# A change to a kernel

A Trainium2 kernel in raw Bass. Each change is traced through the code before it is run; then its result is given, and at the end why.

## The inputs

From the reference program:

~~~python
D_MODEL = 2048
BATCH = 1
SEQ = 256
DEPTH = 2
CHUNK = 64
Q_BLOCK = 128
FOX_HEAD_DIM = 128
FOX_HEADS = D_MODEL // (2 * FOX_HEAD_DIM)
FOX_WIDTH = FOX_HEADS * FOX_HEAD_DIM
CONV_CHANNELS = D_MODEL - FOX_WIDTH
CONV_WIDTH = 31
IN0_WIDTH = 3 * FOX_WIDTH + FOX_HEADS + 2 * CONV_CHANNELS
GDN_HEAD_DIM = 128
GDN_QK_HEADS = D_MODEL // GDN_HEAD_DIM
GDN_V_HEADS = 2 * GDN_QK_HEADS
GDN_QK_WIDTH = GDN_QK_HEADS * GDN_HEAD_DIM
GDN_V_WIDTH = GDN_V_HEADS * GDN_HEAD_DIM
GDN_QKV_WIDTH = 2 * GDN_QK_WIDTH + GDN_V_WIDTH
SHORT_CONV = 4
IN1_WIDTH = GDN_QKV_WIDTH + GDN_V_WIDTH + 2 * GDN_V_HEADS
D_FF = -(-8 * D_MODEL // (3 * 256)) * 256
N_EVEN = (DEPTH + 1) // 2
N_ODD = DEPTH // 2
NORM_EPS = 1e-6
kernel_name = "hybrid_fox_conformer_gdn_trunk"
~~~

The reference program's inputs, by name, type and shape:

~~~text
x: float32 [1, 256, 2048]
norm_mix0: float32 [1, 2048]
w_in0: float32 [1, 2048, 5128]
fgate_bias0: float32 [1, 8]
conv_w0: float32 [1, 31, 1024]
conv_b0: float32 [1, 1024]
conv_ln_g0: float32 [1, 1024]
conv_ln_b0: float32 [1, 1024]
w_out0: float32 [1, 2048, 2048]
norm_mix1: float32 [1, 2048]
w_in1: float32 [1, 2048, 12352]
short_conv1: float32 [1, 4, 8192]
a_log1: float32 [1, 32]
dt_bias1: float32 [1, 32]
o_norm1: float32 [1, 128]
w_out1: float32 [1, 4096, 2048]
norm_ffn: float32 [2, 2048]
w_gate: float32 [2, 2048, 5632]
w_up: float32 [2, 2048, 5632]
w_down: float32 [2, 5632, 2048]
final_norm: float32 [2048]
~~~

## The kernel

This version passes the check below. Parts that the changes do not touch are left out, as marked.

~~~python
import math
from contextlib import ExitStack
import concourse.bass as bass
from concourse import mybir
F32 = mybir.dt.float32
F32R = mybir.dt.float32r
BF16 = mybir.dt.bfloat16
ALU = mybir.AluOpType
ACT = mybir.ActivationFunctionType
AX = mybir.AxisListType
P = 128
T = 256
TT = T // P
D = 2048
KT = D // P
GW = 512
GM = GW // P
NCH = 4
# ... lines 19 to 22 left out
CT = 8
# ... lines 24 to 27 left out
SETS = 4
SQ = QK_HEADS // SETS
SV = V_HEADS // SETS
# ... lines 31 to 36 left out
class Group:
    def __init__(self, w, col, rhs, kind, kc=4, row=0, step=0, at=0, norm=None):
        self.w, self.col, self.rhs, self.kind = w, col, rhs, kind
        self.kc, self.row, self.step, self.at, self.norm = kc, row, step, at, norm
class Segment:
# ... lines 42 to 48 stand in the diff
    def __init__(self, s, i, b):
        self.s, self.i, self.b, self.g = s, i, b, s.groups[b]
        self.G = s.first + len(s.groups) * i + b
# ... lines 52 to 59 stand in the diff
    @property
    def silu(self):
        return self.count(self.s.silu, self.s.silu_of)
    @property
    def starts(self):
        return isinstance(self.i, int) and self.i == 0 and self.b == 0
def plan():
    def ffn(layer, norm):
# ... lines 68 to 72 left out
        def down(p, final=None):
            kc = 4 if p < 2 else 3
# ... lines 75 to 90 left out
    segs += [Segment("in1_first", 1, qkv(0)),
             Segment("in1", SETS - 1, z(0) + qkv(1), deltanet=True),
             Segment("in1_last", 1, z(SETS - 1) + [Group("out1", GW * n, "x", "resid", at=n) for n in range(4)],
# ... lines 94 to 104 stand in the diff
        s.resid, s.pair = resid, pair
        resid += s.n * sum(g.kind == "resid" for g in s.groups)
        if s.groups[0].kind == "gate":
            pair += s.n
    return segs
def trunk(nc, x, norm_mix0, w_in0, fgate_bias0, conv_w0, conv_b0, conv_ln_g0, conv_ln_b0, w_out0,
# ... lines 111 to 122 left out
    ctx = ExitStack()
    with ctx:
# ... lines 125 to 129 left out
        def sb(name, shape, dt=F32, at=None):
            size = 2 if dt == BF16 else 4
            for s in shape[1:]:
                size *= s
            if at is None:
                at = region((size + 31) // 32 * 32)
            return nc.alloc_sbuf_tensor_at(name, shape, dt, offset=base + at)
        base = (nc.sbuf_base + 31) // 32 * 32
        raw = sb("raw", [P, NCH, 4, GW])
        w_hi = sb("w_hi", [P, 2, 4, GW], F32R)
        w_lo = sb("w_lo", [P, 2, 4, GW], F32R)
# ... lines 141 to 143 left out
        hs = [sb(f"hs{p}", [P, KT, 2, T], F32R, at=h_at + p * 32768) for p in range(2)]
        r_at = region(KT * T * 4)
        xT = sb("xT", [P, KT, T], at=r_at)
        xn_at = region(8192)
# ... lines 148 to 154 stand in the diff
        rstd = sb("rstd", [P, T])
        ident = sb("ident", [P, P])
        ones = sb("ones", [P, P])
# ... lines 158 to 186 left out
        conv = sb("conv", [P, CT, T], at=xn_at)
# ... lines 188 to 211 left out
        gate_el = sb("gate_el", [P, 2 * TT, V_HEADS], at=slot_at[15] + 768)
        g_set = sb("g_set", [P, TT, SV])
        o_ss = sb("o_ss", [P, 2, 4])
# ... lines 215 to 231 stand in the diff
        wsm_in, wsm_hi, wsm_lo, wsm_mm = [sem(f"wsm_in{n}") for n in range(2)], sem("wsm_hi"), sem("wsm_lo"), sem("wsm_mm")
        sp_dve, sp_act = sem("sp_dve"), sem("sp_act")
        fox_pe0, fox_cp = sem("fox_pe0"), sem("fox_cp")
        glu_sig, glu_made, conv_step = sem("glu_sig"), sem("glu_made"), sem("conv_step")
        conv_start, conv_act, conv_pool = sem("conv_start"), sem("conv_act"), sem("conv_pool")
        ln_pe, ln_dve, ln_act = sem("ln_pe"), sem("ln_dve"), sem("ln_act")
        vt_pe, vt_act = sem("vt_pe"), sem("vt_act")
        fx_pe = [sem(f"fx_pe{p}") for p in range(2)]
        fx_dve = [sem(f"fx_dve{p}") for p in range(2)]
        fx_act = [sem(f"fx_act{p}") for p in range(2)]
        fx_pool = [sem(f"fx_pool{p}") for p in range(2)]
        gg_pe, gg_dve, gg_act = sem("gg_pe"), sem("gg_dve"), sem("gg_act")
        sc_step, conv_silu = sem("sc_step"), sem("conv_silu")
        l2_act, l2_pe, l2_dve, gset_ready = sem("l2_act"), sem("l2_pe"), sem("l2_dve"), sem("gset_ready")
        gd_pe = [sem(f"gd_pe{p}") for p in range(2)]
        gd_dve = [sem(f"gd_dve{p}") for p in range(2)]
        gd_act = [sem(f"gd_act{p}") for p in range(2)]
# ... lines 249 to 255 stand in the diff
            return {"x": xs, "h0": hs[0], "h1": hs[1]}[g.rhs]
        def walk(eng, visit, peel_first=True):
            before = None
            for s in segs:
                last = len(s.groups) - 1
                def round_(i, before, end):
                    for b in range(last + 1):
                        kc = s.next_kc if end and b == last else s.groups[(b + 1) % (last + 1)].kc
# ... lines 264 to 269 stand in the diff
                    round_(0, before, s.n == 1)
                if hi - lo == 1:
                    round_(lo, Place(s, lo - 1, last), lo == s.n - 1)
                elif hi > lo:
                    with eng.Fori(lo, hi) as i:
                        round_(i, Place(s, i - 1, last) if peel_first else None, False)
                if hi < s.n and s.n > lo:
                    round_(s.n - 1, Place(s, s.n - 2, last), True)
                before = Place(s, s.n - 1, last)
            return before
        def apart(pool):
            pool.sem_inc(pool_mark, 1)
        def set_of(here):
            return here.i if here.s.name == "in1" else SETS - 1
        def resid_no(here):
            return here.s.resid + (here.g.at if here.s.name == "in1_last" else here.i)
        def og_rows(j):
            return og_save[bass.ds(SV * P * j, SV * P), :].rearrange("(h p) t -> p h t", p=P)
        def rest(j, n):
            for _ in range(0 if isinstance(j, int) and j == SETS - 1 else n):
                yield
        def tick(steps, n=1):
            for _ in range(n):
                next(steps[0], None)
        def is_first(G):
            return isinstance(G, int) and G == 0
        def sync_program(sp_e):
            sp_e.dma_start(stage[:], x.rearrange("o (t p) d -> p (o t) d", p=P)).then_inc(x_in, 16)
            def load(here, before, kc):
                g, G = here.g, here.G
                w = weights[g.w]
                for c in range(NCH):
                    if not is_first(G):
                        sp_e.wait_ge(lo_ready, 8 * G + 2 * c - 6)
# ... lines 304 to 313 left out
        def pool_program(pool):
            steps = [0]
            def link(ins):
                steps[0] += 1
                ins.then_inc(const_step, 1)
                pool.wait_ge(const_step, steps[0])
# ... lines 320 to 355 left out
            for k in range(KT):
                pool.wait_ge(x_copied, k + 1)
                if k:
                    pool.wait_ge(sq_added, k)
                nc.gpsimd.tensor_tensor(sq_one[:], xT[:, k], xT[:, k], ALU.mult).then_inc(sq_made, 1)
                pool.wait_ge(sq_made, k + 1)
                nc.gpsimd.tensor_tensor(sq_acc[:], sq_acc[:], sq_one[:], ALU.add).then_inc(sq_added, 1)
            def resid_row(here, m):
                t0 = 4 * (here.g.at if here.s.name == "in1_last" else here.i)
                return xT[:, bass.ds(t0 + m, 1), :].rearrange("p a t -> p (a t)")
# ... lines 366 to 381 stand in the diff
                            nc.gpsimd.tensor_tensor(sq_one[:], row, row, ALU.mult).then_inc(sq_made, 1)
                            pool.wait_ge(sq_made, n + 1)
                            nc.gpsimd.tensor_tensor(sq_acc[:], sq_acc[:], sq_one[:], ALU.add).then_inc(sq_added, 1)
                if g.kind == "glu_gate":
                    pool.wait_ge(glu_sig, i + 1)
                    nc.gpsimd.tensor_tensor(u_pad[:, 4 * i:4 * i + 4, CONV_W - 1:], gt[:], ut[:],
                                            ALU.mult).then_inc(glu_made, 1)
# ... lines 389 to 395 stand in the diff
                    hb = hs[g.at % 2]
                    hi = hb[:, bass.ds(4 * i, 4), 0, :]
                    nc.gpsimd.tensor_copy(hi, ut[:]).then_inc(h_hi, 1)
                    pool.wait_ge(h_hi, q + 1)
                    apart(pool)
                    nc.gpsimd.tensor_tensor(hb[:, bass.ds(4 * i, 4), 1, :], ut[:], hi.bitcast(F32),
                                            ALU.subtract).then_inc(h_ready, 1)
            steps = [iter(())]
            def visit(here, before, kc):
                s, i, b, g = here.s, here.i, here.b, here.g
                if s.name == "out0" and here.starts:
                    fox_pool(pool)
                    before = None
# ... lines 409 to 412 left out
                if here.starts and g.kind == "resid" and g.norm is not None:
                    pool.wait_ge(ss_ready, g.norm)
                    pool.memset(sq_acc[:], 0.0).then_inc(sq_zeroed, 1)
                    pool.wait_ge(sq_zeroed, g.norm)
                if s.name == "down2" and s.resid < 16 and here.starts:
                    pool.wait_ge(acc_ready, 4 * s.first)
                    pool.dma_start(wsm[:], w_in1[0, :, BA_COL:BA_COL + 64]
                                   .rearrange("(k p) n -> p k n", p=P)).then_inc(wsm_in[1], 16)
                if s.deltanet:
                    if b == 0:
                        steps[0] = gdn_pool(pool, set_of(here))
                    if s.name == "in1_last" and b == 2:
                        pool.wait_ge(l2_dve, 2 * SETS)
                        pool.dma_start(qk_in[:].rearrange("p a b t -> p (a b) t"), og_rows(0)).then_inc(og_back, 16)
                    for c in range(NCH):
                        tick(steps, 6)
                        if s.name == "in1_last" and b == 2 and c == 0:
                            pool.wait_ge(og_ready, 2)
                            pool.dma_start(qk_in[:].rearrange("p a b t -> p (a b) t"), og_rows(1)).then_inc(og_back, 16)
                    if b == len(s.groups) - 1:
                        for _ in steps[0]:
                            pass
                        if s.name == "in1_last":
                            pool.dma_start(og_old[:], og_rows(2)).then_inc(og_back, 16)
            walk(pool, visit)
        def scalar_program(act):
            def split_hi(G, c, kc, h):
                act.wait_ge(raw_in[c], 16 * G + 16)
                if not (isinstance(G, int) and G == 0 and c < 2):
                    if c == 1:
                        act.wait_ge(acc_ready, 4 * G)
                    else:
# ... lines 445 to 462 stand in the diff
                    act.wait_ge(xn_ready, n + 1)
                    act_apart(act)
                    nc.scalar.activation(xs[:, bass.ds(4 * i, 4), 0, :], xn[:, 0], ACT.Copy).then_inc(xsh_ready, 1)
            def og_upper(c0, count, src):
                for c in range(c0, c0 + count):
                    k = 4 * (c % 4)
                    dst = xs if c < 4 else hs[0]
                    a = 4 * (c % 2)
                    nc.scalar.activation(dst[:, k:k + 4, 0, :], src[:, a:a + 4], ACT.Copy).then_inc(og_hi, 1)
            rows = [(norm_mix0, G_MIX0, 16), (norm_mix1, G_MIX1, 16), (norm_ffn, G_FFN0, 32),
# ... lines 473 to 489 left out
            nc.scalar.activation(vec[:], aux[0][:, 0:NVEC], ACT.Copy).then_inc(const_cp, 1)
            nc.scalar.activation(conv_w[:].rearrange("p w c -> p (w c)"), aux[1][:, 0:248], ACT.Copy).then_inc(const_cp, 1)
            nc.scalar.activation(short_w[:].rearrange("p w c -> p (w c)"), aux[2][:, 0:256], ACT.Copy).then_inc(const_cp, 1)
            nc.scalar.activation(bias[:], aux[3][:, 0:72], ACT.Copy).then_inc(const_cp, 1)
# ... lines 494 to 500 stand in the diff
                act.wait_ge(xn_ready, c + 1)
                nc.scalar.activation(xs[:, 4 * c:4 * c + 4, 0, :], xn[:, c % 2], ACT.Copy).then_inc(xsh_ready, 1)
            split_hi(0, 0, 4, 0)
            split_hi(0, 0, 4, 1)
            steps = [iter(())]
            def visit(here, before, kc):
                s, i, b, g, G = here.s, here.i, here.b, here.g, here.G
                if s.name == "out0" and here.starts:
                    post(before)
                    before = None
# ... lines 511 to 515 left out
                if s.name == "in1_last" and b == 2:
                    act.wait_ge(og_back, 16)
                    act.wait_ge(acc_ready, 4 * G)
                    og_upper(0, 2, qk_old)
                if s.name == "out1b" and here.starts:
                    for p in range(2):
                        act.wait_ge(gd_dve[p], ND * 2 * SETS)
                        act.wait_ge(gd_pe[p], NP * 2 * SETS)
                    act.wait_ge(og_back, 48)
                    og_upper(4, 2, og_old)
                    og_upper(6, 2, og)
                for c in range(NCH):
                    def split(h):
                        if c < NCH - 1:
                            split_hi(G, c + 1, g.kc, h)
                        elif kc:
                            split_hi(G + 1, 0, kc, h)
# ... lines 533 to 536 left out
                    if s.name == "in1_last" and b == 2 and c == 1:
                        act.wait_ge(og_back, 32)
# ... lines 539 to 541 left out
                    if here.starts and c == 1 and g.norm is not None and g.kind != "resid" and s.name in NORMED:
                        norm_act(act, g.norm)
                    narrow_act(act, here, c)
                    if s.name == "qkv":
                        conv_taps_act(act, 12 * i + 4 * b + c - 1)
# ... lines 547 to 553 stand in the diff
                    for _ in steps[0]:
                        pass
            walk(act, visit)
            norm_act(act, 4)
            for k in range(KT // 2):
                act.wait_ge(y_pe, k + 1)
# ... lines 560 to 575 stand in the diff
            kind = here.g.kind
# ... lines 577 to 583 stand in the diff
                for p in range(2):
                    act.wait_ge(gd_pe[p], NP * (2 * here.i + 1) + P_KT)
            dst = {"gdn_q": qk_in[:, 0], "gdn_k": qk_in[:, 1], "gdn_v0": vs[:, 0:4], "gdn_v1": vs[:, 4:8],
                   "gdn_z0": zs[:, 0:4], "gdn_z1": zs[:, 4:8]}[kind]
            src = gt if here.b in here.s.conv_of else ut
            nc.scalar.activation(dst, src[:], ACT.Silu).then_inc(conv_silu, 1)
        def norm_act(act, n):
            act.wait_ge(ss_ready, n + 1)
            nc.scalar.activation(rms[:], aux[0][:, 0:T], ACT.Sqrt, bias=eps[:, 0:1], scale=1.0 / D).then_inc(rms_ready, 1)
# ... lines 593 to 610 left out
        def small_act(act, which, n):
            act.wait_ge(wsm_in[which], 16)
            nc.scalar.activation(wsm_s[:, :, 0:n], wsm[:, :, 0:n], ACT.Copy).then_inc(wsm_hi, 1)
        def softplus_act(act, n):
            act.wait_ge(sp_dve, SPD * n + 3)
            nc.scalar.activation(sp[2][:], sp[1][:], ACT.Exp, scale=-1.0).then_inc(sp_act, 1)
            act.wait_ge(sp_dve, SPD * n + 4)
            nc.scalar.activation(sp[4][:], sp[3][:], ACT.Ln).then_inc(sp_act, 1)
        def fox_gate_act(act):
            act.wait_ge(fox_pe0, 1)
            nc.scalar.activation(ncT[:], aux[1][0:HEADS0, 0:T], ACT.Copy, scale=-math.sqrt(P)).then_inc(fox_cp, 1)
            nc.scalar.activation(cq[:].rearrange("p t h -> p (t h)"), aux[2][:, 0:16], ACT.Copy).then_inc(fox_cp, 1)
        def ln_act_steps(act):
            for h in range(HEADS0):
                if h == HEADS0 // 2:
                    act.wait_ge(ln_dve, 1)
                    nc.scalar.activation(u_sq[:], conv[:], ACT.Square).then_inc(ln_act, 1)
                act.wait_ge(vt_pe, h + 1)
                nc.scalar.activation(v_tok[:, h], aux[2 + h % 2][:, 0:T], ACT.Copy).then_inc(vt_act, 1)
            act.wait_ge(ln_pe, 2)
            nc.scalar.activation(rms[:], aux[1][:, 0:T], ACT.Sqrt, bias=eps[:, 0:1], scale=1.0 / 1024).then_inc(ln_act, 1)
# ... lines 632 to 668 left out
        def gdn_act(act, j):
# ... lines 670 to 675 left out
            for n in range(4):
                q = n < 2
                nc.scalar.activation(qk_sq[:, n // 2, 2 * (n % 2):2 * (n % 2) + 2, :].rearrange("p a t -> p (a t)"),
                                     aux[n][:], ACT.Ln, bias=eps[:, 1:2] if q else eps[:, 0:1],
                                     scale=float(P) if q else 1.0).then_inc(l2_act, 1)
# ... lines 681 to 690 left out
        def gdn_act_steps(act, j, u):
# ... lines 692 to 701 left out
            for p in range(2):
# ... lines 703 to 705 left out
                nc.scalar.activation(flat(slot[p][3][:]), aux[2 * p + 1][:], ACT.Copy).then_inc(gd_act[p], 1)
# ... lines 707 to 709 left out
            for lv in range(1, LEVELS):
                for p in range(2):
                    act.wait_ge(gd_pe[p], NP * n + P_LV(lv, 0))
                    nc.scalar.activation(flat(slot[p][2][:]), aux[2 * p][:], ACT.Copy).then_inc(gd_act[p], 1)
# ... lines 714 to 716 left out
                if lv < LEVELS - 1:
                    for p in range(2):
                        act.wait_ge(gd_pe[p], NP * n + P_LV(lv, 2))
                        nc.scalar.activation(flat(slot[p][6][:]), aux[2 * p][:], ACT.Copy).then_inc(gd_act[p], 1)
# ... lines 721 to 723 left out
            for p in range(2):
                act.wait_ge(gd_pe[p], NP * n + P_U)
                nc.scalar.activation(flat(slot[p][4][:]), aux[2 * p][:], ACT.Copy).then_inc(gd_act[p], 1)
                act.wait_ge(gd_pe[p], NP * n + P_W)
                nc.scalar.activation(flat(slot[p][5][:]), aux[2 * p + 1][:], ACT.Copy).then_inc(gd_act[p], 1)
# ... lines 729 to 731 left out
            for c in range(1, 4):
                t, r = c // 2, slice(64 * (c % 2), 64 * (c % 2) + 64)
                for p in range(2):
                    a = 2 * u + p
                    act.wait_ge(gd_dve[p], ND * n + D_VN(c))
                    for b in range(2):
                        nc.scalar.activation(slot[p][1][r, 2 * b + t, :], aux[2 * p][r, (2 + b) * P:(3 + b) * P], ACT.Copy,
                                             scale=gate_ec[r, t, bass.ds(SV * j + 2 * a + b, 1)]).then_inc(gd_act[p], 1)
# ... lines 740 to 754 left out
        def vector_program(dve):
            def split_lo(G, c, kc, h):
                dve.wait_ge(hi_ready, 8 * G + 2 * c + h + 1)
# ... lines 758 to 790 stand in the diff
                    return fox_tiles(here)
                return gt[:] if kind in ("gate", "glu_gate") else ut[:]
            def gain_split(n, i):
                for k in range(4):
                    kt = 4 * i + k
                    last = nc.vector.tensor_scalar(xn[:, 0, k],
                                                   xT[:, bass.ds(kt, 1), :].rearrange("p a t -> p (a t)"),
                                                   vec[:, bass.ds(NORM_COL[n] + kt, 1)], None, ALU.mult)
                last.then_inc(xn_ready, 1)
                dve.wait_ge(xsh_ready, 4 * n + i + 1)
                nc.vector.tensor_tensor(xs[:, bass.ds(4 * i, 4), 1, :], xn[:, 0],
# ... lines 802 to 817 stand in the diff
                    dst = xs if c < 4 else hs[0]
                    dve.wait_ge(og_hi, c + 1)
                    nc.vector.tensor_tensor(dst[:, k:k + 4, 1, :], src[:, a:a + 4], dst[:, k:k + 4, 0, :].bitcast(F32),
                                            ALU.subtract).then_inc(og_ready, 1)
            def conv_step_of(here, q):
                s = q // 2
                n0 = 4 * here.conv
                i, b = here.i, here.b - here.s.conv_of[0]
                j = i + 1 if here.s.name == "in1" else 0
                ct = (4 * j, 16 + 4 * j, 32 + 8 * j, 36 + 8 * j)[b]
# ... lines 828 to 834 stand in the diff
                        last = nc.vector.tensor_scalar(gt[:, m], ut[:, m], w, None, ALU.mult)
                    else:
                        last = nc.vector.scalar_tensor_tensor(gt[:, m, s:T], ut[:, m, 0:T - s], w, gt[:, m, s:T],
# ... lines 838 to 841 left out
            dve.wait_ge(x_copied, KT)
            for c in range(4):
                if c >= 2:
                    dve.wait_ge(xs_ready, c - 1)
# ... lines 846 to 853 left out
            split_lo(0, 0, 4, 0)
            split_lo(0, 0, 4, 1)
            steps = [iter(())]
# ... lines 857 to 863 stand in the diff
                if s.deltanet and b == 0:
                    steps[0] = gdn_dve(dve, set_of(here))
                qk_old = qk_in[:].rearrange("p a b t -> p (a b) t")
# ... lines 867 to 872 left out
                for c in range(NCH):
                    def split(h):
                        if c < NCH - 1:
                            split_lo(G, c + 1, g.kc, h)
# ... lines 877 to 882 stand in the diff
                    if c < NCH - 1 or not on:
                        split(1)
                    if s.name == "in1_last" and b == 2 and c == 1:
# ... lines 886 to 893 left out
                    if c < NCH - 1:
                        for h in range(4):
                            q = 4 * c + h - 2
                            tick(steps, 1 if on else 0)
# ... lines 898 to 920 stand in the diff
                nc.vector.tensor_tensor(sq_acc[:], sq_acc[:], one, ALU.add).then_inc(sq_added, 1)
            norm_dve(dve, 4)
            for c in range(4):
# ... lines 924 to 928 left out
        def first_lower(dve, c):
            dve.wait_ge(xsh_ready, c + 1)
            nc.vector.tensor_tensor(xs[:, 4 * c:4 * c + 4, 1, :], xn[:, c % 2],
                                    xs[:, 4 * c:4 * c + 4, 0, :].bitcast(F32), ALU.subtract).then_inc(xs_ready, 1)
        def norm_dve(dve, n):
            dve.wait_ge(rms_ready, 2 * n + 2)
            nc.vector.reciprocal(rstd[:], rms[:]).then_inc(rstd_ready, 1)
# ... lines 936 to 962 left out
        def fox_gate_dve(dve):
# ... lines 964 to 967 left out
            steps = [1]
# ... lines 969 to 1000 left out
        def gates_dve1(dve):
# ... lines 1002 to 1008 left out
            steps = [SPD + 1]
# ... lines 1010 to 1047 left out
        def conv_taps_act(act, n):
            if n == 0:
                act.wait_ge(glu_made, 2)
            for k in range(2 * n + 1, min(2 * n + 3, CONV_W)) if n >= 0 else ():
                if k > 2:
                    act.wait_ge(conv_pool, k - 2)
                for m in range(CT - CONV_DVE):
                    ct = CONV_DVE + m
                    last = nc.scalar.activation(prod[:, k % 2, m], u_pad[:, ct, k:k + T], ACT.Copy,
                                                scale=conv_w[:, k, ct:ct + 1])
# ... lines 1058 to 1138 left out
        def gdn_dve_steps(dve, j, u):
# ... lines 1140 to 1147 left out
            for p in range(2):
                dve.wait_ge(gd_pe[p], NP * n + P_KK)
                dve.wait_ge(gd_act[p], NA * n + A_DECAY)
                kk = aux[2 * p + 1][:, 0:256].rearrange("p (t i) -> p t i", t=TT)
# ... lines 1152 to 1326 left out
        def tensor_program(pe):
            mm, tr = nc.tensor.matmul, nc.tensor.transpose
            pe.wait_ge(const_in, 16 * 15)
            pe.wait_ge(const_step, N_CONST_PE)
            tr(aux[0][:, 0:NVEC], vrow[0:NVEC, 0, :], ident[0:NVEC, 0:NVEC]).then_inc(const_pe, 1)
            tr(aux[1][:, 0:124], vrow[0:124, 1, :], ident[0:124, 0:124]).then_inc(const_pe, 1)
            tr(aux[1][:, 124:248], vrow[0:124, 2, :], ident[0:124, 0:124]).then_inc(const_pe, 1)
            tr(aux[2][:, 0:128], vrow[:, 3, :], ident[:]).then_inc(const_pe, 1)
            tr(aux[2][:, 128:256], vrow[:, 4, :], ident[:]).then_inc(const_pe, 1)
            mm(aux[3][:, 0:72], ones[0:1, :], brow[:], start=True, stop=True).then_inc(const_pe, 1)
            pe.wait_ge(x_in, 16)
            for k in range(0, KT, 2):
                if k >= 8:
# ... lines 1340 to 1346 stand in the diff
                pe.wait_ge(sq_added, 16 * n + 16)
                mm(aux[0][:, 0:T], ones[:], sq_acc[:], start=True, stop=True)
                for t in range(TT):
                    last = mm(aux[0][:, T + t:T + t + 1], sq_acc[:, t * P:(t + 1) * P], ones[:, 0:1], start=True, stop=True)
                last.then_inc(ss_ready, 1)
            def narrow(which, n):
                pe.wait_ge(wsm_lo, which + 1)
                for t in range(TT):
                    o = aux[3][:, 2 * n * t:2 * n * (t + 1)]
                    for k in range(KT):
                        fr = slice(t * P, (t + 1) * P)
                        mm(o, xs[:, k, 0, fr], wsm_s[:, k, 0:2 * n], start=k == 0, stop=k == KT - 1,
                           skip_group_check=True)
                        last = mm(o[:, 0:n], xs[:, k, 1, fr], wsm_s[:, k, 0:n], start=False, stop=k == KT - 1,
                                  skip_group_check=True)
# ... lines 1362 to 1364 left out
            steps = [iter(())]
            def visit(here, before, kc_):
                s, i, b, g, G = here.s, here.i, here.b, here.g, here.G
                r = rhs_of(g)
                if s.name == "out0" and here.starts:
# ... lines 1370 to 1376 left out
                    for c in range(CT):
                        last = mm(aux[1][:, 0:T], ones[:], u_sq[:, c], start=c == 0, stop=c == CT - 1)
                    last.then_inc(ln_pe, 1)
                    fox_pe_steps(pe, mm, tr)
                if s.deltanet and b == 0:
                    steps[0] = gdn_pe(pe, mm, tr, set_of(here))
                for c in range(NCH):
                    pe.wait_ge(lo_ready, 8 * G + 2 * c + 2)
                    if s.name in NORMED and here.starts:
                        pe.wait_ge(xs_ready, 4 * g.norm + c + 1)
                    if s.name == "in1_last" and b == 2:
                        pe.wait_ge(og_ready, c + 1)
                    if s.name == "out1b":
                        pe.wait_ge(og_ready, 4 + c + 1)
                    if s.name.startswith("down"):
                        pe.wait_ge(h_ready, DOWN_NEEDS(s, g))
                    if s.name == "out0" and c == 0:
                        pe.wait_ge(ln_dve, 4)
                        for p in range(2):
                            pe.wait_ge(fx_dve[p], 5 * HEADS0 // 2)
                    for m in range(GM):
# ... lines 1398 to 1413 stand in the diff
                                elif m == GM - 1:
                                    last.then_inc(w_used, 1)
                            if s.deltanet and 4 * m + k in (2, 5, 7, 10, 12, 15):
                                tick(steps)
                    if s.name in NORMED and here.starts and c == 1:
                        norm(g.norm)
                n = G - s.first
                if s.name == "glu" and n == 0:
                    narrow(0, HEADS0)
                if s.name == "glu" and n == 1:
# ... lines 1424 to 1453 left out
            for k in range(KT // 2):
# ... lines 1455 to 1457 left out
                for t in range(TT):
                    for h in range(2):
                        last = tr(aux[(2 * k + t) % 4][:, h * P:(h + 1) * P], xT[:, 2 * k + h, t * P:(t + 1) * P], ident[:])
                last.then_inc(y_pe, 1)
        def DOWN_NEEDS(s, g):
# ... lines 1463 to 1469 stand in the diff
                    pe.wait_ge(vt_act, h - 1)
                for t in range(TT):
                    last = tr(aux[2 + h % 2][:, t * P:(t + 1) * P], vT[:, h, t * P:(t + 1) * P], ident[:])
# ... lines 1473 to 1672 left out
SPD = 12
# ... lines 1674 to 1733 left out
~~~

## The check

Each version is built for the chip and then run in the instruction-level simulator with its race detector on. The run must end, and the outputs must be finite and agree with the reference within bounds. A version can fail by a data race, a semaphore race, a deadlock, NaN or inf, wrong values, a read of memory that it has not written, or a refusal by the build. The simulator fills memory that was never written with NaN and refuses most reads of bytes that still belong to an earlier tile. The race detector takes semaphore waits and drains, with what follows from them, as order. Queue order serves between TensorE's matmuls and transposes, except in the row-tile case below; on another engine it does not order a compute instruction's write after an earlier compute instruction's read, whatever the distance. It also counts as data races, when nothing orders them, two engines on one PSUM bank and 32-partition quadrant, reads included; two matmuls from different row tiles of one tiling mode into one bank and quadrant; and two Pool instructions in which different Q7 cores both read or both write the same 16 partitions, the cores being counted from each operand's start partition. A wait on an engine's compute instruction covers its earlier compute instructions. Most reads of SBUF or PSUM bytes last written under another tensor's name are refused, padding included.

## Change 1, to the kernel above

~~~diff
--- before.py
+++ after.py
@@ -42,7 +42,6 @@
     def __init__(self, name, n, groups, deltanet=False):
         self.name, self.n, self.groups = name, n, groups
         self.deltanet = deltanet
-        self.scaled_of = [b for b, g in enumerate(groups) if g.kind != "resid"]
         self.conv_of = [b for b, g in enumerate(groups) if g.kind[:5] in ("gdn_q", "gdn_k", "gdn_v")]
         self.silu_of = [b for b, g in enumerate(groups) if g.kind.startswith("gdn")]
 class Place:
@@ -52,8 +51,10 @@
     def count(self, base, which):
         return base + len(which) * self.i + which.index(self.b)
     @property
-    def scaled(self):
-        return self.count(self.s.scaled, self.s.scaled_of)
+    def half(self):
+        n = len(self.s.groups)
+        assert isinstance(self.i, int) or n % 2 == 0
+        return (self.s.first + self.b + (n * self.i if n % 2 else 0)) % 2
     @property
     def conv(self):
         return self.count(self.s.conv, self.s.conv_of)
@@ -94,11 +95,10 @@
                      deltanet=True),
              Segment("out1b", 4, [Group("out1", 0, "h0", "resid", row=2048, step=GW, norm=3)])]
     segs += ffn(1, 3)
-    at = resid = pair = scaled = conv = silu = 0
+    at = resid = pair = conv = silu = 0
     for n, s in enumerate(segs):
-        s.first, s.scaled, s.conv, s.silu = at, scaled, conv, silu
+        s.first, s.conv, s.silu = at, conv, silu
         at += s.n * len(s.groups)
-        scaled += s.n * len(s.scaled_of)
         conv += s.n * len(s.conv_of)
         silu += s.n * len(s.silu_of)
         s.next_kc = segs[n + 1].groups[0].kc if n + 1 < len(segs) else 0
@@ -148,7 +148,6 @@
         xn = sb("xn", [P, 2, 4, T], at=xn_at)
         ut = sb("ut", [P, GM, T])
         gt = sb("gt", [P, GM, T])
-        tmp = sb("tmp", [P, 2, T])
         sq_acc = sb("sq_acc", [P, T])
         sq_one = sb("sq_one", [P, T])
         rms = sb("rms", [P, T])
@@ -215,17 +214,17 @@
         o_rs = sb("o_rs", [P, 2, 4])
         assert top[0] <= 212800, top[0]
         ctx.enter_context(nc.sbuf_tensor("arena", [P, top[0] // 4], F32))
-        acc = ctx.enter_context(nc.psum_tensor("acc", [P, GM, GW], F32))
+        acc = ctx.enter_context(nc.psum_tensor("acc", [P, 2, GM // 2, 2, T], F32))
         aux = [ctx.enter_context(nc.psum_tensor(f"aux{n}", [P, 512], F32)) for n in range(4)]
         def sem(name):
             return ctx.enter_context(nc.semaphore(name))
         raw_in = [sem(f"raw_in{n}") for n in range(NCH)]
         hi_ready, lo_ready, w_used = sem("hi_ready"), sem("lo_ready"), sem("w_used")
-        acc_ready, tmp_ready, acc_free = sem("acc_ready"), sem("tmp_ready"), sem("acc_free")
+        acc_ready, acc_free = sem("acc_ready"), sem("acc_free")
         const_in, x_in, const_step, const_pe, const_cp = (sem(n) for n in
             ("const_in", "x_in", "const_step", "const_pe", "const_cp"))
         x_trans, x_copied = sem("x_trans"), sem("x_copied")
-        resid_added, sq_made, sq_added = sem("resid_added"), sem("sq_made"), sem("sq_added")
+        sq_made, sq_added = sem("sq_made"), sem("sq_added")
         ss_ready, rms_ready, rstd_ready = sem("ss_ready"), sem("rms_ready"), sem("rstd_ready")
         xn_ready, xsh_ready, xs_ready = sem("xn_ready"), sem("xsh_ready"), sem("xs_ready")
         gate_silu, h_prod, h_hi, h_ready = sem("gate_silu"), sem("h_prod"), sem("h_hi"), sem("h_ready")
@@ -249,7 +248,7 @@
         gd_pool = [sem(f"gd_pool{p}") for p in range(2)]
         pool_mark, act_mark = sem("pool_mark"), sem("act_mark")
         fg_tmp, fox_lf = sem("fg_tmp"), sem("fox_lf")
-        og_saved, og_back, scaled = sem("og_saved"), sem("og_back"), sem("scaled")
+        og_saved, og_back = sem("og_saved"), sem("og_back")
         og_hi, og_ready, sq_zeroed = sem("og_hi"), sem("og_ready"), sem("sq_zeroed")
         y_made, y_pe, y_out, out_sent = sem("y_made"), sem("y_pe"), sem("y_out"), sem("out_sent")
         def rhs_of(g):
@@ -264,6 +263,11 @@
                         here = Place(s, i, b)
                         visit(here, before, kc)
                         before = here
+                if len(s.groups) % 2:
+                    for i in range(s.n):
+                        round_(i, before, i == s.n - 1)
+                        before = Place(s, i, last)
+                    continue
                 lo = int(peel_first or s.first == 0)
                 hi = s.n if s.next_kc == s.groups[0].kc else s.n - 1
                 if lo:
@@ -366,16 +370,10 @@
             def post(here):
                 s, i, g, G = here.s, here.i, here.g, here.G
                 if g.kind == "resid":
-                    R = resid_no(here)
-                    for m in range(GM):
-                        pool.wait_ge(acc_free, 4 * G + m + 1)
-                        apart(pool)
-                        row = resid_row(here, m)
-                        nc.gpsimd.tensor_tensor(row, row, ut[:, m], ALU.add).then_inc(resid_added, 1)
                     if g.norm is not None:
                         for m in range(GM):
                             n = 16 * g.norm + 4 * i + m
-                            pool.wait_ge(resid_added, 4 * R + m + 1)
+                            pool.wait_ge(acc_free, 2 * G + m // 2 + 1)
                             pool.wait_ge(sq_added, n)
                             apart(pool)
                             row = resid_row(here, m)
@@ -389,7 +387,7 @@
                 if g.kind == "up":
                     q = s.pair + i
                     pool.wait_ge(gate_silu, q + 1)
-                    pool.wait_ge(scaled, here.scaled + 1)
+                    pool.wait_ge(acc_free, 2 * G + 2)
                     nc.gpsimd.tensor_tensor(ut[:], gt[:], ut[:], ALU.mult).then_inc(h_prod, 1)
                     pool.wait_ge(h_prod, q + 1)
                     apart(pool)
@@ -445,18 +443,13 @@
                         act.wait_ge(w_used, 3 * G + (c - 1 if c else 0))
                 k = slice(0, 2) if h == 0 else slice(2, kc)
                 nc.scalar.activation(w_hi[:, c % 2, k], raw[:, c, k], ACT.Copy).then_inc(hi_ready, 1)
-            def sums(G, m):
-                act.wait_ge(acc_ready, 4 * G + m + 1)
-                if not (is_first(G) and m < 2):
-                    act.wait_ge(acc_free, 4 * G + m - 1)
-                nc.scalar.activation(tmp[:, m % 2], acc[:, m, T:2 * T], ACT.Copy).then_inc(tmp_ready, 1)
             def post(here):
                 s, i, g, G = here.s, here.i, here.g, here.G
                 if g.kind == "gate":
-                    act.wait_ge(scaled, here.scaled + 1)
+                    act.wait_ge(acc_free, 2 * G + 2)
                     nc.scalar.activation(gt[:], gt[:], ACT.Silu).then_inc(gate_silu, 1)
                 if g.kind == "glu_gate":
-                    act.wait_ge(scaled, here.scaled + 1)
+                    act.wait_ge(acc_free, 2 * G + 2)
                     nc.scalar.activation(gt[:], gt[:], ACT.Sigmoid).then_inc(glu_sig, 1)
                 if g.kind == "resid" and g.norm in (1, 2, 3):
                     n = 4 * g.norm + i
@@ -494,7 +487,7 @@
             for k in range(0, KT, 2):
                 act.wait_ge(x_trans, k // 2 + 1)
                 for h in range(2):
-                    nc.scalar.activation(xT[:, k + h], acc[:, (k // 2) % 4, h * T:(h + 1) * T], ACT.Copy)\
+                    nc.scalar.activation(xT[:, k + h], acc[:, (k // 4) % 2, (k // 2) % 2, h], ACT.Copy)\
                         .then_inc(x_copied, 1)
             act.wait_ge(const_step, N_CONST)
             for c in range(4):
@@ -547,7 +540,10 @@
                     if c < NCH - 1:
                         tick(steps, 4 if s.deltanet else 0)
                     else:
-                        in_turn(steps, s.deltanet, lambda m: sums(G, m), split)
+                        tick(steps, 2 if s.deltanet else 0)
+                        if s.deltanet:
+                            split(1)
+                        tick(steps, 4 if s.deltanet else 0)
                     if c == 2 and before is not None and before.g.kind.startswith("gdn"):
                         silu_act(act, before)
                 if s.deltanet and b == len(s.groups) - 1:
@@ -560,16 +556,6 @@
                 for t in range(TT):
                     nc.scalar.activation(stage[:, t, k * T:(k + 1) * T], aux[(2 * k + t) % 4][:, 0:T], ACT.Copy)\
                         .then_inc(y_out, 1)
-        def in_turn(steps, on, sum_, split):
-            for n, m in enumerate((0, None, 1, None, 2, 3)):
-                if on and n in (0, 1, 3, 4):
-                    tick(steps)
-                if m is not None:
-                    sum_(m)
-                if on and n in (2, 5):
-                    tick(steps)
-                if on and n == 1:
-                    split(1)
         def act_apart(act):
             act.sem_inc(act_mark, 1)
         def silu_act(act, here):
@@ -577,7 +563,7 @@
             if here.b in here.s.conv_of:
                 act.wait_ge(sc_step, 8 * here.conv + 8)
             else:
-                act.wait_ge(scaled, here.scaled + 1)
+                act.wait_ge(acc_free, 2 * here.G + 2)
             if here.s.name == "in1" and kind in ("gdn_q", "gdn_k"):
                 act.wait_ge(l2_dve, 2 * here.i + 2)
             if here.s.name == "in1" and kind == "gdn_v0":
@@ -758,33 +744,37 @@
                 k = slice(0, 2) if h == 0 else slice(2, kc)
                 nc.vector.tensor_tensor(w_lo[:, c % 2, k], raw[:, c, k], w_hi[:, c % 2, k].bitcast(F32),
                                         ALU.subtract).then_inc(lo_ready, 1)
-            def sums(here, m, dst):
-                dve.wait_ge(tmp_ready, 4 * here.G + m + 1)
-                nc.vector.tensor_tensor(dst, acc[:, m, 0:T], tmp[:, m % 2], ALU.add).then_inc(acc_free, 1)
+            def evict(here):
+                room(here)
+                scale = rstd[:].unsqueeze(1).to_broadcast([P, 2, T])
+                for q in range(GM // 2):
+                    dve.wait_ge(acc_ready, 4 * here.G + 2 * q + 2)
+                    if here.g.kind == "resid":
+                        t0 = 4 * (here.g.at if here.s.name == "in1_last" else here.i) + 2 * q
+                        rows = xT[:, bass.ds(t0, 2), :]
+                        nc.vector.tensor_tensor(rows, acc[:, here.half, q], rows, ALU.add).then_inc(acc_free, 1)
+                    else:
+                        nc.vector.tensor_tensor(place(here)[:, 2 * q:2 * q + 2], acc[:, here.half, q], scale, ALU.mult)\
+                            .then_inc(acc_free, 1)
             def fox_tiles(here):
                 return (qT, kT, vT)[int(here.g.kind[3])][:, 4 * here.i:4 * here.i + 4]
-            def room(here, before):
+            def room(here):
                 s, i, b, kind = here.s, here.i, here.b, here.g.kind
-                if kind == "resid":
-                    if not (isinstance(here.i, int) and resid_no(here) == 0):
-                        dve.wait_ge(resid_added, 4 * resid_no(here))
-                    if s.pair:
-                        dve.wait_ge(h_ready, s.pair)
-                    if s.name == "in1_last":
-                        dve.wait_ge(conv_silu, s.silu + 2)
-                elif kind == "gate":
+                if kind == "gate":
+                    if s.pair and here.starts:
+                        dve.wait_ge(conv_silu, 6 * SETS)
                     if not (isinstance(i, int) and i + s.pair == 0):
                         dve.wait_ge(h_prod, s.pair + i)
                 elif kind == "up":
                     if not (isinstance(i, int) and i + s.pair == 0):
                         dve.wait_ge(h_ready, s.pair + i)
-                    dve.wait_ge(resid_added, 4 * s.resid)
                 elif kind == "glu_val" and i:
                     dve.wait_ge(glu_made, i)
                 elif kind.startswith("gdn"):
-                    dve.wait_ge(resid_added, 4 * s.resid)
-                    if before is not None and before.g.kind.startswith("gdn"):
-                        dve.wait_ge(conv_silu, before.silu + 1)
+                    if s.name == "in1_first" and b == 0:
+                        dve.wait_ge(h_ready, 11)
+                    else:
+                        dve.wait_ge(conv_silu, here.silu)
             def place(here):
                 kind = here.g.kind
                 if kind.startswith("fox"):
@@ -802,16 +792,10 @@
                                         xs[:, bass.ds(4 * i, 4), 0, :].bitcast(F32), ALU.subtract).then_inc(xs_ready, 1)
             def post(here):
                 g = here.g
-                if g.kind == "resid":
-                    if g.norm in (1, 2, 3):
-                        dve.wait_ge(resid_added, 4 * resid_no(here) + 4)
-                        dve.wait_ge(xs_ready, 4 * g.norm + here.i)
-                        gain_split(g.norm, here.i)
-                    return
-                dve.wait_ge(acc_free, 4 * here.G + 4)
-                dst = place(here)
-                nc.vector.tensor_tensor(dst, dst, rstd[:].unsqueeze(1).to_broadcast([P, 4, T]), ALU.mult)\
-                    .then_inc(scaled, 1)
+                if g.kind == "resid" and g.norm in (1, 2, 3):
+                    dve.wait_ge(acc_free, 2 * here.G + 2)
+                    dve.wait_ge(xs_ready, 4 * g.norm + here.i)
+                    gain_split(g.norm, here.i)
             def og_lower(c0, count, src):
                 for c in range(c0, c0 + count):
                     k, a = 4 * (c % 4), 4 * (c % 2)
@@ -828,7 +812,7 @@
                 if s:
                     dve.wait_ge(sc_step, 2 * n0 + q - 1)
                 else:
-                    dve.wait_ge(scaled, here.scaled + 1)
+                    dve.wait_ge(acc_free, 2 * here.G + 2)
                 for m in range(2 * (q % 2), 2 * (q % 2) + 2):
                     w = short_w[:, 3 - s, bass.ds(ct + m, 1)]
                     if s == 0:
@@ -857,7 +841,7 @@
             def visit(here, before, kc):
                 s, i, b, g, G = here.s, here.i, here.b, here.g, here.G
                 if s.name == "out0" and here.starts:
-                    post(before)
+                    evict(before)
                     before = None
                     ln_dve_steps(dve)
                     fox_dve(dve)
@@ -877,6 +861,8 @@
                         elif kc:
                             split_lo(G + 1, 0, kc, h)
                     on = s.deltanet
+                    if c == 0 and before is not None:
+                        evict(before)
                     tick(steps, 1 if on and c < NCH - 1 else 0)
                     split(0)
                     tick(steps, 1 if on and c < NCH - 1 else 0)
@@ -898,23 +884,20 @@
                             if taps and 0 <= q < 8:
                                 conv_step_of(before, q)
                     else:
-                        room(here, before)
-                        dst = place(here)
-                        in_turn(steps, on, lambda m: sums(here, m, dst[:, m]), split)
+                        tick(steps, 2 if on else 0)
+                        if on:
+                            split(1)
+                        tick(steps, 4 if on else 0)
                 if s.deltanet and b == len(s.groups) - 1:
                     for _ in steps[0]:
                         pass
             here = walk(dve, visit)
-            R, i = resid_no(here), here.i
-            dve.wait_ge(sq_added, 16 * 4 + 4 * i)
-            for m in range(GM):
-                row = xT[:, 4 * i + m]
-                dve.wait_ge(acc_free, 4 * here.G + m + 1)
-                nc.vector.tensor_tensor(row, row, ut[:, m], ALU.add).then_inc(resid_added, 1)
+            evict(here)
+            i = here.i
             for m in range(GM):
                 row, n = xT[:, 4 * i + m], 16 * 4 + 4 * i + m
-                one = tmp[:, m % 2]
-                dve.wait_ge(resid_added, 4 * R + m + 1)
+                one = ut[:, m]
+                dve.wait_ge(acc_free, 2 * here.G + m // 2 + 1)
                 nc.vector.tensor_tensor(one, row, row, ALU.mult).then_inc(sq_made, 1)
                 dve.wait_ge(sq_made, n + 1)
                 dve.wait_ge(sq_added, n)
@@ -1340,7 +1323,7 @@
                     pe.wait_ge(x_copied, k - 6)
                 for h in range(2):
                     for t in range(TT):
-                        last = tr(acc[:, (k // 2) % 4, h * T + t * P:h * T + (t + 1) * P],
+                        last = tr(acc[:, (k // 4) % 2, (k // 2) % 2, h, t * P:(t + 1) * P],
                                   stage[:, t, (k + h) * P:(k + h + 1) * P], ident[:])
                 last.then_inc(x_trans, 1)
             def norm(n):
@@ -1398,16 +1381,17 @@
                         if c == 0:
                             if is_first(G):
                                 pe.wait_ge(x_copied, KT)
-                            else:
-                                pe.wait_ge(acc_free, 4 * G + m - 3)
+                            elif not (isinstance(G, int) and G == 1) and m % 2 == 0:
+                                pe.wait_ge(acc_free, 2 * G + m // 2 - 3)
                         for k in range(g.kc):
                             kk = g.kc * c + k
                             end = kk == NCH * g.kc - 1
                             cols = slice(m * P, (m + 1) * P)
-                            mm(acc[:, m, :], w_hi[:, c % 2, k, cols], r[:, kk], start=kk == 0, stop=end,
-                               skip_group_check=True)
-                            last = mm(acc[:, m, T:2 * T], w_lo[:, c % 2, k, cols], r[:, kk, 0], start=False,
-                                      stop=end, skip_group_check=True)
+                            o = acc[:, here.half, m // 2, m % 2]
+                            mm(o, w_hi[:, c % 2, k, cols], r[:, kk, 0], start=kk == 0, stop=False, skip_group_check=True)
+                            mm(o, w_hi[:, c % 2, k, cols], r[:, kk, 1], start=False, stop=False, skip_group_check=True)
+                            last = mm(o, w_lo[:, c % 2, k, cols], r[:, kk, 0], start=False, stop=end,
+                                      skip_group_check=True)
                             if k == g.kc - 1:
                                 if c == NCH - 1:
                                     last.then_inc(acc_ready, 1)
@@ -1463,7 +1447,7 @@
             layer_pairs = 0 if s.resid < 16 else 11
             return layer_pairs + min(11, 4 * (g.at + 1))
         def fox_values_pe(pe, tr, s):
-            pe.wait_ge(scaled, s.scaled)
+            pe.wait_ge(acc_free, 2 * s.first)
             pe.wait_ge(fox_cp, 2)
             for h in range(HEADS0):
                 if h >= 2:
~~~

### Trace

1. The diff in order.
- `scaled_of` and `scaled` are dropped. `Place.half` is added (parity of G), and the segment totals lose `scaled`.
- `tmp` (2 KiB per partition) is removed from SBUF.
- `acc` goes from `[P, GM, GW]` to `[P, 2, GM // 2, 2, T]`. Semaphores `tmp_ready`, `resid_added` and `scaled` go.
- `walk` unrolls segments with an odd number of groups.
- Pool `post`: the residual add leaves, and waits move to `acc_free`.
- ACT: `sums` and `in_turn` go, waits move to `acc_free`, and the x copy is reindexed.
- DVE: `evict` replaces `sums` and the scaling, run at c == 0 of the next visit. `room`, `post`, the taps wait and the tail are rewritten.
- PE: x transposes are reindexed, the `acc_free` wait changes, and three T-wide matmuls replace one 2T-wide and one T-wide. `fox_values_pe` waits on `acc_free`.

2. Geometry of `acc`. Bytes per partition are 2·2·2·256·4 = 8192, so four banks, and the four `aux` tensors take the other four. `[half, q]` holds 2·256 fp32 = 2048 bytes, exactly one bank. So m = 0 and m = 1 are the lower and upper 1 KiB of bank (half, 0), and m = 2 and m = 3 share bank (half, 1). Before the change each m had a bank to itself. All eight banks are used, and the space fits.

3. Does `half` follow G? With an even group count, n·i is even, so (first + b) % 2 is the parity of G even for a register i. With an odd count, `walk` takes the new branch with integer i, and n·i is added. The assert therefore holds, since `continue` keeps every odd segment out of `Fori`. A 4-trip segment of one group starting at first = f gives halves f, f+1, f, f+1 mod 2. The parity closes.

4. Reuse of a bank. PE at G waits `acc_free >= 2 * G + m // 2 - 3` at even m. `evict` increments twice per group, so bank q of group G−2 is freed at 2(G−2) + q + 1 = 2G + q − 3. For G = 2, m = 0 it asks for 1, and for m = 2 it asks for 2. For G = 9 it asks for 15 and 16. G = 0 waits `x_copied >= KT`, and G = 1 follows that in the PE queue. The values match.

5. Can DVE read a bank that PE is still writing? `evict` waits `acc_ready >= 4 * G + 2 * q + 2`. For q = 0 this is 4G+2, the last matmul of m = 1 at c = 3. After that increment PE works in bank q = 1 and then in the other half. Both members of the bank are complete, so the read collides with no write.

6. What order do the matmuls into one bank take? The loops are c outermost, then `for m in range(GM)`, then `for k in range(g.kc)`. The accumulation of each m is therefore spread over four values of c, and the groups of m = 0 and m = 1 are open together. The flag is `start=kk == 0` with `kk = g.kc * c + k`, so it is true for every m at c = 0, k = 0. Does the second start disturb the first group? Run G = 0 with kc = 4 and bank (0, 0):
- c = 0, m = 0, kk = 0: start clears the bits of the bank and writes columns 0..255. The next eleven matmuls of kk = 0..3 add. Columns 0..255 hold the part from chunk 0.
- c = 0, m = 1, kk = 0: `o = acc[:, half, 0, 1]`, start=True. The Trainium skill's page on PSUM says that such a matmul clears the written bits, not the data, over the whole 2 KiB bank in every quadrant written. The output has 128 partitions, so all quadrants of columns 0..255 lose their bits too. Then bits are set only on columns 256..511.
- c = 1, m = 0, kk = 4, k = 0: start=False. Bits of columns 0..255 are clear, so the product overwrites. The chunk 0 sum, four k tiles of hi·hi, hi·lo and lo·hi, is gone. Later matmuls add to the overwritten value.
- c = 1, m = 1: bits are set, so it adds and keeps its chunk 0 part.
- c = 3 ends with m = 0 holding kk = 4..15 and m = 1 holding kk = 0..15.

7. The same for bank (0, 1): m = 3's start clears m = 2's bits, so m = 2 loses kk = 0..3. A middle group in the other half behaves the same, and for `down2` with kc = 3 the loss is kk = 0..2 of 12. Is there any line that spares it? The start flag has no dependence on m parity, no zeroing of `acc` is printed, and `skip_group_check=True` is on all three calls. Nothing closes the question. Half of the output columns of every projection accumulated in `acc` come out as partial sums.

8. Does another fault come earlier? First, the x transposes: `[(k // 4) % 2, (k // 2) % 2, h]` cycles k = 0, 2, 4, 6 through four banks, and k = 8 waits `x_copied >= 2`, the pair that used that bank. They accumulate nothing, so repeated starts in one bank are harmless.

9. `room` for the SBUF targets. The gdn groups wait `conv_silu >= here.silu`, the count of all earlier Silu reads; in1_first b == 0 waits `h_ready >= 11`, the end of layer 0's pairs, which covers `gt` through `h_prod`. Layer 1's first gate waits `conv_silu >= 24`, covering every gdn read. `up` waits on `h_ready`, and the residual path no longer touches `ut`. These reads are ordered.

10. Residual. `evict` adds `acc[:, half, q]`, shape [P, 2, T], to two rows of `xT`; one PSUM input is legal for VectorE. Pool squares row m after `acc_free >= 2G + m//2 + 1`, which is that pair's eviction. `gain_split` waits 2G + 2. In the tail `one = ut[:, m]` is written by DVE before it is read, and `ut`'s last Pool reader is behind `h_ready`, on which the last down projection depends.

11. Deadlock? DVE at c == 0 of G+1 waits for `acc_ready` of G, whose last weight chunk was split during visit G. PE for G+1, c = 0 uses the other half, and its `acc_free` refers to G−1, already evicted in visit G. There is no cycle. Uses of `tmp` or the removed semaphores in left-out lines cannot be judged.

12. Are the damaged values finite? The overwritten sums are ordinary partial dot products, and no unwritten byte enters. The residual rows of even m receive about three quarters of their sum, the norms rescale, and the results stay finite but far from a float32 reference.

13. Weighing. The orderings and space examined hold. The shared bank with two open groups, both starting with `start=kk == 0`, loses the first chunk of m = 0 and m = 2 on every schedule, without an error. The forecast is a run that ends cleanly with wrong values.

Verdict before the run: it gives wrong values (chance of passing: 3 in 100).

### Result

The version deadlocked.

~~~text
DeadlockException: Deadlock detected!
simulate(): machine quiescent with 41 timeline(s) still parked — deadlock:
  core 0 I-15256: parked on SemWait { wait: SyncWait { sync_type: semaphore, id: 105, ant_name: Some("lo_ready"), wait_mode: sem_ge_imm, wait_value: Some(188), wait_reg: None }, receive_overhead_ns: 29 }
  core 0 I-152
~~~

## Trying a fix

The printed, cut message shows one waiter for `lo_ready >= 188`. By `8 * G + 2 * c + 2` that is PE at G = 23, c = 1; by `8 * G + 2 * c - 6` it is SP at G = 24, c = 1. Both lack DVE's split, which follows `evict(before)` of G = 22. The first layer's input and output projections take 10 + 4 groups and four pairs take 8, so G = 22 likely starts the second pair segment, with `s.pair == 4`. The new `if s.pair and here.starts:` then waits for `conv_silu >= 24`, but in layer 0 no gdn group has run. The wait belongs to layer 1's first segment, where eleven pairs precede. Steps 6 and 7 also found a fault that this stop hides: only the even m may start a bank.

~~~diff
--- before.py
+++ after.py
@@ -762,5 +762,5 @@
                 s, i, b, kind = here.s, here.i, here.b, here.g.kind
                 if kind == "gate":
-                    if s.pair and here.starts:
+                    if s.pair == 11 and here.starts:
                         dve.wait_ge(conv_silu, 6 * SETS)
                     if not (isinstance(i, int) and i + s.pair == 0):
@@ -1389,5 +1389,6 @@
                             cols = slice(m * P, (m + 1) * P)
                             o = acc[:, here.half, m // 2, m % 2]
-                            mm(o, w_hi[:, c % 2, k, cols], r[:, kk, 0], start=kk == 0, stop=False, skip_group_check=True)
+                            mm(o, w_hi[:, c % 2, k, cols], r[:, kk, 0], start=kk == 0 and m % 2 == 0, stop=False,
+                               skip_group_check=True)
                             mm(o, w_hi[:, c % 2, k, cols], r[:, kk, 1], start=False, stop=False, skip_group_check=True)
                             last = mm(o, w_lo[:, c % 2, k, cols], r[:, kk, 0], start=False, stop=end,
~~~

With eleven pairs counted, only layer 1's first gate waits for the 24 Silu reads, all issued by then, so layer 0 runs on. The even m clears each bank once; the odd m finds clear bits in its own columns, overwrites, then adds, and both keep all chunks. Space and counts do not change. The risk is a race in layer 1 that the early stop hid. Chance of passing: 77 in 100.

The patched version failed with a semaphore race.

~~~text
SemaphoreRace: DVE (I-11071) increments semaphore 116:sq_made from 76 to 77 and is not ordered after Pool (I-2532)'s wait for it >= 65, which can be met by Pool (I-2530) (incremented it to 65) and also by this update: on hardware the wait may pass after either.
~~~

### A second try, on top of the first

The first fault is gone: DVE now reaches its closing steps, and another fault shows that the deadlock hid. The end runs with `i = 3`, so `n = 16 * 4 + 4 * i + m` is 76 at m = 0, and DVE I-11071 raises `sq_made` from 76 to 77. Pool I-2532 waits for 65, the first square of norm 4, which Pool I-2530 made. DVE has so far waited only for its own `acc_free` there; its `wait_ge(sq_added, n)` follows the square. The change dropped `dve.wait_ge(sq_added, 16 * 4 + 4 * i)`, which had stood before. A repair can put the count 76 of `sq_added` ahead of that increment: Pool reaches it after all its waits on `sq_made`. Moving the loop's own wait up supplies it.

~~~diff
--- before.py
+++ after.py
@@ -899,7 +899,7 @@
                 one = ut[:, m]
                 dve.wait_ge(acc_free, 2 * here.G + m // 2 + 1)
+                dve.wait_ge(sq_added, n)
                 nc.vector.tensor_tensor(one, row, row, ALU.mult).then_inc(sq_made, 1)
                 dve.wait_ge(sq_made, n + 1)
-                dve.wait_ge(sq_added, n)
                 nc.vector.tensor_tensor(sq_acc[:], sq_acc[:], one, ALU.add).then_inc(sq_added, 1)
             norm_dve(dve, 4)
~~~

At m = 0 DVE waits for Pool's 76th addition, which follows every Pool wait on `sq_made`, so the increment to 77 is ordered. For m = 1 to 3 the counts 77 to 79 come from DVE's own additions. No cycle arises, since Pool's last rows need only evictions that DVE has already issued. The remaining risk is a hidden race elsewhere or wrong values, as the outputs have not been compared yet. Chance of passing: 83 in 100.

The patched version passed the check.

The run confirms that the version ends with outputs in bounds and no race; it was not run on a chip. The two patches cure the faults and keep the change. No run tested the `start` hunk alone. DVE's first closing square no longer overlaps Pool's last additions. "waited only for its own `acc_free` there" is false of the closing steps: `evict(here)` also waits for PE's `acc_ready`. The place of G = 22 was a guess at left-out lines.

## Why change 1 failed

The code gives the deciding rule: an engine must not wait for a count whose increments can come only after that wait has passed. Before the change the residual groups of `in1_last` waited for `conv_silu`, where all 24 could come. A chip would hang too; the Trainium skill's page on debugging hangs names unsatisfiable semaphore waits as a cause. For the second fault, an increment that a wait for at least a count did not count, but that could meet it in place of one that it counted, must be ordered after that wait or after the increments that it counted; the dropped `sq_added` wait gave that order.

The trace in hindsight. Step 9 went wrong by omission: "Layer 1's first gate waits `conv_silu >= 24`" is true, but layer 0's later gates wait for it too. The step read the intention into `s.pair and here.starts` and did not evaluate `s.pair` at layer 0's later gate segments. The printed `pair += s.n` and the `4 * (g.at + 1)` of `DOWN_NEEDS` give 4 and 8 there. Step 11's "There is no cycle" checked `acc_ready` and `acc_free`, not the waits inside `room`. Step 13's "The orderings and space examined hold" and its forecast of a run that ends cleanly rest on those two steps and fall with them.

Steps 6 and 7 stand by the Trainium skill's page on PSUM: `start=kk == 0` for both halves of a bank would lose sums. No run shows it, since the deadlock comes first and the patched version starts a bank at even m alone.

Step 10 looked at the tail's data but passed over the removed `dve.wait_ge(sq_added, 16 * 4 + 4 * i)`. The second run showed the semaphore race that this left.

To carry over. When a change adds a semaphore wait guarded by a running count, evaluate the guard at every segment of that kind, and check that the increments it needs can come without anything that depends on passing that wait. When a change drops a wait, check also whether it ordered an increment of a semaphore on which another engine waits.
